# A change to a kernel

A Trainium2 kernel in Tile. Each change is traced through the code before it is run; then its result is given, and at the end why.

## The inputs

From the reference program:

~~~python
D_MODEL = 1024
BATCH = 1
SEQ = 256
DEPTH = 2
HEAD_DIM = 64
ATTN_WIDTH = D_MODEL
N_Q_HEADS = ATTN_WIDTH // HEAD_DIM
N_KV_HEADS = N_Q_HEADS // 4
Q_PER_KV = N_Q_HEADS // N_KV_HEADS
KV_WIDTH = N_KV_HEADS * HEAD_DIM
WINDOW = 128
ATTN_BLOCK = 128
D_INNER = D_MODEL
SSM_HEAD_DIM = 64
N_SSM_HEADS = D_INNER // SSM_HEAD_DIM
N_SSM_GROUPS = 2
SSM_HEADS_PER_GROUP = N_SSM_HEADS // N_SSM_GROUPS
D_STATE = 128
CONV_WIDTH = 4
CHUNK = 128
CONV_CH = D_INNER + 2 * N_SSM_GROUPS * D_STATE
MIX_WIDTH = ATTN_WIDTH + D_INNER
IN_SPLITS = tuple(int(s) for s in np.cumsum([ATTN_WIDTH, KV_WIDTH, KV_WIDTH, ATTN_WIDTH, D_INNER, CONV_CH]))
IN_WIDTH = IN_SPLITS[-1] + N_SSM_HEADS
DEEPNORM_ALPHA = (2.0 * DEPTH) ** 0.25
DEEPNORM_BETA = (8.0 * DEPTH) ** -0.25
LN_EPS = 1e-5
RMS_EPS = 1e-5
DEPTH_2 = 1
GRID_W = 64
EPS = 1e-6
D_CONV = 1024
CONV_WIDTH_2 = 3
N_HEADS = 8
N_KV_HEADS_2 = 2
HEAD_DIM_2 = 128
AXIS_DIM = HEAD_DIM_2 // 2
ROPE_THETA = 10000.0
Q_BLOCK = 128
def setup_inputs(seed=0):
    out = dict(first_inputs(seed))
    for name, value in second_inputs(seed + 1).items():
        if name != "x":
            out[name + "_2"] = value
    for name, value in third_inputs(seed + 2).items():
        if name != "x":
            out[name + "_3"] = value
    return out
def setup_inputs(seed=0):
    import zlib
    import numpy as np
    out = dict(_drawn_inputs(seed))
    spreads = {}
    factors = {'conv_b': 3.544,
     'ssm_norm_w': 3.882,
     'sinks': 4.005,
     'q_norm_g_2': 8.0,
     'k_norm_g_2': 8.0,
     'b_ada_3': 7.264,
     'norm_w_3': 7.271,
     'q_lora_norm_w_3': 8.0,
     'kv_lora_norm_w_3': 8.0,
     'w_uq_3': 3.139,
     'qn_nope_a_3': 8.0,
     'qn_rope_a_3': 8.0,
     'kn_nope_a_3': 8.0,
     'kn_rope_a_3': 8.0,
     'qn_b_3': 8.0,
     'kn_b_3': 8.0}
    for name, (base, spread) in spreads.items():
        noise = np.random.default_rng([zlib.crc32(name.encode()), seed]).standard_normal(out[name].shape)
        drawn = base * np.exp(spread * noise) if base else spread * noise
        out[name] = __import__('jax').numpy.asarray(drawn.astype(out[name].dtype))
    for name, factor in factors.items():
        out[name] = (out[name] * factor).astype(out[name].dtype)
    return out
~~~

## The kernel

This version passes the check below. Parts that the changes do not touch are left out, as marked.

~~~python
import math
from contextlib import ExitStack
from itertools import chain, cycle, islice, zip_longest
import numpy as np
import concourse.bass as bass
import concourse.tile as tile
from concourse import mybir
F32 = mybir.dt.float32
F32R = mybir.dt.float32r
I32 = mybir.dt.int32
AF = mybir.ActivationFunctionType
ALU = mybir.AluOpType
AX = mybir.AxisListType.X
PSUM = bass.MemoryType.PSUM
P = 128
T = 256
D = 1024
NT = T // P
NK = D // P
ALPHA = 4.0 ** 0.25
NEG = 1.0e30
GR = 2048
def _perm_attn():
    cols = []
    for gp in range(2):
        for i in range(4):
            for p in range(2):
                h = 4 * (2 * gp + p) + i
                cols += range(64 * h, 64 * h + 64)
    return np.array(cols)
PERM_ATTN = _perm_attn()
PERM_ROPE = np.concatenate([np.arange(0, 128, 2), np.arange(1, 128, 2)])
class Packer:
    def __init__(self):
        self.parts, self.off, self.kt, self.at = [], {}, {}, 0
# ... lines 36 to 49 left out
    def array(self):
        return np.concatenate(self.parts)
class Cols:
    def __init__(self):
        self.parts, self.off, self.n = [], {}, 0
    def add(self, name, v):
        v = np.asarray(v)
        a = v.reshape(-1, P).T
        self.off[name] = (self.n, a.shape[1])
        self.parts.append(a)
        self.n += a.shape[1]
    def array(self):
        return np.ascontiguousarray(np.concatenate(self.parts, axis=1))
class Rows:
    def __init__(self):
        self.parts, self.off, self.n = [], {}, 0
    def add(self, name, v):
        v = np.asarray(v).reshape(-1)
        self.off[name] = (self.n, v.size)
        self.parts.append(v)
        self.n += v.size
    def array(self):
        return np.ascontiguousarray(np.concatenate(self.parts or [np.zeros(1, np.float32)]))[None, :]
def consts():
    f = np.float32
    i = np.arange(P)
    c = Cols()
    c.parts.append(np.eye(P, dtype=f)); c.off["ident"] = (c.n, P); c.n += P
# ... lines 78 to 85 left out
    c.parts.append(np.tile(np.arange(32, dtype=f), (P, 1))); c.off["iota"] = (c.n, 32); c.n += 32
# ... lines 87 to 90 left out
def pack_block1(L, a):
    f = lambda n: np.asarray(a[n])
    w_in, w_out = f("w_in"), f("w_out")
    for l in range(2):
        w = w_in[l]
        q, k, v, za, zs, xbc, dt = np.split(w, np.cumsum([1024, 256, 256, 1024, 1024, 1536]), axis=1)
        L.pk.add(f"q{l}", q[:, PERM_ATTN], 8, 256)
        L.pk.add(f"k{l}", k, 8, 256)
        L.pk.add(f"v{l}", np.concatenate([v, dt], axis=1), 3, 272)
        L.pk.add(f"bc{l}", xbc[:, 1024:], 8, 256)
        L.pk.add(f"xs{l}", xbc[:, :1024], 8, 256)
# ... lines 102 to 117 left out
def pack_block2(L, a):
    f = lambda n: np.asarray(a[n + "_2"])[0]
    w = f("w_in")
    cb, cc, cx, q, k, v, gc, ga = np.split(w, np.cumsum([1024, 1024, 1024, 1024, 256, 256, 1024]), axis=1)
    hp = lambda m: m.reshape(m.shape[0], -1, P)[:, :, PERM_ROPE].reshape(m.shape[0], -1)
    L.pk.add("mq", hp(q), 8, 256)
    L.pk.add("mkv", np.concatenate([hp(k), v], axis=1), 4, 512)
    for i in range(4):
        s = slice(256 * i, 256 * i + 256)
        L.pk.add(f"mcc{i}", cc[:, s], 8, 256)
        L.pk.add(f"mcx{i}", cx[:, s], 8, 256)
        L.pk.add(f"mcb{i}", cb[:, s], 8, 256)
    L.pk.add("mgc", gc, 8, 256)
    L.pk.add("mga", ga, 8, 256)
    L.pk.add("mco", f("w_conv_out"), 8, 256)
    L.pk.add("mao", f("w_attn_out"), 8, 256)
    L.pk.add("mo", f("w_o"), 2, 1024)
    L.cols.add("n1g", f("norm1_g"))
    L.cols.add("n2g", f("norm2_g"))
# ... lines 137 to 148 left out
    tab = np.concatenate([rot, np.tile(np.cos(ang), (2, 1)), np.tile(np.sin(ang), (2, 1))], axis=1)
# ... lines 150 to 153 left out
    w2 = f("w2").reshape(16, 2, 2, 4, P, D).transpose(0, 3, 1, 4, 2, 5)
    wm = np.empty((16, 24, P, GR), np.float32)
    wm[:, 0:16:2] = w1.reshape(16, 8, P, GR)
    wm[:, 1:16:2] = w3.reshape(16, 8, P, GR)
    wm[:, 16:] = w2.reshape(16, 8, P, GR)
    L.big["wm"] = wm
def pack_block3(L, a):
    f = lambda n: np.asarray(a[n + "_3"])
    w = f("w_in")[0]
    cq, ckv, kr, ga, qb, kb, vb, fb, gb, ma, mb = np.split(
        w, np.cumsum([384, 256, 32, 512, 512, 512, 512, 8, 512, 1024]), axis=1)
    L.pk.add("ada", f("w_ada")[0], 4, 512)
    L.pk.add("kvf", np.concatenate([kr, fb, kb, vb], axis=1), 4, 356)
    L.pk.add("lora", np.concatenate([cq, ckv], axis=1), 8, 256)
    L.pk.add("ga3", ga, 8, 256)
    L.pk.add("qb", qb, 8, 256)
    L.pk.add("gb3", gb, 8, 256)
    L.pk.add("ma3", ma, 8, 256)
    L.pk.add("mb3", mb, 8, 256)
    L.pk.add("uq", f("w_uq")[0], 3, 512)
    L.pk.add("ukv", f("w_ukv")[0], 2, 512)
    L.pk.add("bra", f("w_branch_a")[0], 4, 512)
    L.pk.add("brb", f("w_branch_b")[0], 4, 512)
    L.pk.add("out3", f("w_out")[0], 2, 1024)
    one = np.ones(64, np.float32)
    L.cols.add("nw3", f("norm_w")[0])
    L.cols.add("qlw", f("q_lora_norm_w")[0])
    L.cols.add("kvlw", f("kv_lora_norm_w")[0])
    L.cols.add("qnb", np.tile(f("qn_b")[0], 2))
    L.cols.add("knb", np.tile(f("kn_b")[0], 2))
# ... lines 184 to 186 left out
    L.rows.add("bf", f("b_f")[0])
    L.rows.add("qnr", f("qn_rope_a")[0])
    L.rows.add("knr", f("kn_rope_a")[0])
    L.big["bada"] = np.ascontiguousarray(f("b_ada")[0].reshape(6, 512))
    L.big["posn"] = np.ascontiguousarray(f("positions")[0].reshape(NT, P).T)
    i = np.arange(P)
    j = np.arange(2 * P)
    z = np.float32(0)
    q = np.concatenate([np.where(i[None, :] // 64 <= i[:, None] // 64, z, np.float32(-NEG)),
                        np.where(j[None, :] // 64 <= (i[:, None] + P) // 64, z, np.float32(-NEG)),
                        np.where(i[None, :] <= i[:, None], z, np.float32(NEG)),
                        np.where(j[None, :] <= i[:, None] + P, z, np.float32(NEG))], axis=1)
    L.big["mask3"] = np.ascontiguousarray(q.astype(np.float32))
    sel = np.zeros((P, P), np.float32)
    sel[[0, 1, 32, 64, 96]] = 1.0
    half = np.zeros((P, 2), np.float32)
    half[:64, 0] = 1.0
    half[64:, 1] = 1.0
    inv = np.float32(10000.0) ** (-np.arange(0, 32, 2, dtype=np.float32) / np.float32(32))
    L.big["ada_c"] = np.ascontiguousarray(np.concatenate([sel, half, np.tile(inv, (P, 1))], axis=1).astype(np.float32))
class Net:
    def __init__(self, tc, L, ap, ctx, tags, raw_bufs=4, half_bufs=3, ahead=2):
        self.tc, self.nc, self.L, self.ap = tc, tc.nc, L, ap
        self.const = ctx.enter_context(tc.tile_pool(name="const", bufs=1))
        self.act = ctx.enter_context(tc.tile_pool(name="act", bufs=1))
        self.ps = ctx.enter_context(tc.tile_pool(name="ps", bufs=1, space=PSUM))
        self.tags, self.raw_bufs, self.half_bufs, self.ahead = tags, raw_bufs, half_bufs, ahead
        self.stream = "n"
        self.back = iter(())
        self.extra = {}
        self.lagn = 2
        self.moe_stream([], ["raw"])
        nc = self.nc
        n = L.cst.n
        self.cst = self.const.tile([P, n], F32, name="cst")
        self.colt = self.const.tile([P, L.cols.n], F32, name="colt")
        nr = max(1, L.rows.n)
        self.rowt = self.const.tile([P, nr], F32, name="rowt")
        self.ident = self.c("ident")
        self.ones = self.c("ones")
    def consts(self):
        nc, ap = self.nc, self.ap
        nc.sync.dma_start(self.cst, ap["cst"])
        nc.sync.dma_start(self.colt, ap["cols"])
        nc.sync.dma_start(self.rowt, ap["rows"].to_broadcast([P, self.rowt.shape[1]]))
    def cut(self, t, shape):
        n = int(np.prod(shape[1:]))
        t = t[:, :n]
        if len(shape) == 3:
            t = t.rearrange("p (a b) -> p a b", a=shape[1])
        elif len(shape) == 4:
            t = t.rearrange("p (a b c) -> p a b c", a=shape[1], b=shape[2])
        return t
    def sm(self, shape, name, dt=F32):
        n = int(np.prod(shape[1:]))
        for size, bufs in ((16, 12), (64, 10 if self.stream == "s" else 4), (160, 1)):
            if n <= size:
                return self.cut(self.act.tile([P, size], dt, name=name, tag=f"{self.stream}{size}", bufs=bufs), shape)
        raise ValueError(shape)
    def tl(self, tag, shape, name, dt=F32):
        size, bufs = self.tags[tag]
        return self.cut(self.act.tile([P, size], dt, name=name, tag=tag, bufs=bufs), shape)
    def a8(self, name, tag, dt=F32):
        return self.slot(tag, name, dt)
    def c(self, name):
        o, n = self.L.cst.off[name]
        return self.cst[:, o:o + n]
    def col(self, name):
        o, n = self.L.cols.off[name]
        return self.colt[:, o:o + n]
    def row(self, name):
        o, n = self.L.rows.off[name]
        return self.rowt[:, o:o + n]
    def mm(self, name="mm"):
        return self.ps.tile([P, 512], F32, name=name, tag="mm", bufs=3)
    def aux(self, name="aux"):
        return self.ps.tile([P, 512], F32, name=name, tag="aux", bufs=3)
    def po(self, name="o"):
        return self.ps.tile([P, 512], F32, name=name, tag="o", bufs=2)
    def slot(self, tag, name, dt=F32):
        bufs = {"raw": self.raw_bufs, "half": self.half_bufs}.get(tag, 1)
        return self.act.tile([P, GR], dt, name=name, tag=tag, bufs=bufs)
    def raw(self, off, n):
        t = self.slot("raw", "raw")
        src = bass.AP(tensor=self.ap["wd"].tensor, offset=self.ap["wd"].offset + off, ap=[[n, P], [1, n]])
        self.nc.sync.dma_start(t[:, :n], src)
        return t
    def plan(self, names):
        self.todo = self.halves(names)
        self.order = []
    def halves(self, names):
        nc = self.nc
        for name in names:
            extra = list(self.extra.get(name, ()))
            left = self.count(name)
            for off, k0, nk, c0, ncol in self.L.pk.off[name]:
                t = self.raw(off, nk * ncol)
                step = GR // 2 // ncol
                for s0 in range(0, nk, step):
                    s1 = min(nk, s0 + step)
                    n = (s1 - s0) * ncol
                    w = self.slot(extra.pop() if left <= len(extra) else "half", "whl", F32R)
                    left -= 1
                    hi, lo = w[:, :n], w[:, GR // 2:GR // 2 + n]
                    src = t[:, s0 * ncol:s1 * ncol]
                    nc.scalar.activation(hi, src, AF.Copy)
                    nc.vector.tensor_tensor(lo, src, hi.bitcast(F32), op=ALU.subtract)
                    v = lambda x: x.rearrange("p (k c) -> p k c", k=s1 - s0)
                    yield name, (k0 + s0, s1 - s0, c0, ncol, v(hi), v(lo))
    def prepare(self, n):
        for _ in range(n):
            nxt = next(self.todo, None)
            if nxt is not None:
                self.order.append(nxt)
    def count(self, name):
        return sum(-(-nk // (GR // 2 // ncol)) for _, _, nk, _, ncol in self.L.pk.off[name])
    def weights(self, name):
        for _ in range(self.count(name)):
            self.prepare(self.ahead + 1 - len(self.order))
            got, item = self.order.pop(0)
            assert got == name, (got, name)
            yield item
            next(self.back, None)
    def dense_f(self, name, x, evict, side=iter(()), every=1):
        nc = self.nc
# ... lines 312 to 314 left out
        for i, (k0, nk, c0, ncol, wh, wl) in enumerate(self.weights(name)):
# ... lines 316 to 332 left out
            if (i + 1) % every == 0:
                next(side, None)
    def dense_t(self, name, x, nkt, evict, head=0, tail=0, done=None, side=iter(())):
        ps = {}
        parts = []
        total = self.count(name)
        for i, part in enumerate(self.weights(name)):
            parts.append(part)
            next(side, None)
            if i + 1 < head or total - tail < i + 1 < total:
                continue
            if len(parts) == 1:
                self.rows_part(parts, range(NT), x, nkt, evict, ps)
            else:
                for t in range(NT):
                    self.rows_part(parts, (t,), x, nkt, evict, ps)
                    if done and i + 1 == total:
                        done(t)
            parts = []
    def rows_part(self, parts, tiles, x, nkt, evict, ps):
        nc = self.nc
        for k0, nk, c0, ncol, wh, wl in parts:
            step = min(512, ncol)
            for kk in range(nk):
                kt = k0 + kk
                xh, xl = x(kt)
                for t in tiles:
                    ts = slice(t * P, t * P + P)
                    for j in range(0, ncol, step):
# ... lines 362 to 366 left out
                        js = slice(j, j + n)
                        first, last = kt == 0, kt == nkt - 1
                        nc.tensor.matmul(o, xh[:, ts], wh[:, kk, js], start=first, stop=False, skip_group_check=True)
                        nc.tensor.matmul(o, xh[:, ts], wl[:, kk, js], start=False, stop=False, skip_group_check=True)
                        nc.tensor.matmul(o, xl[:, ts], wh[:, kk, js], start=False, stop=last, skip_group_check=True)
                        if last:
                            evict(o, t, c, n)
    def both(self, *gens):
        for _ in zip_longest(*gens):
            yield
    def lag(self, n):
        work, now = [], [0]
        def push(f):
            work.append((now[0] + n, f))
        def steps():
            while True:
                now[0] += 1
                while work and work[0][0] <= now[0]:
                    work.pop(0)[1]()
                yield
        def flush():
            while work:
                work.pop(0)[1]()
        return push, steps(), flush
    def drain(self, gen):
        for _ in gen:
            pass
    def kt(self, t):
        return t.rearrange("p (k t) -> p k t", t=T)
    def rstd(self, v, shape, name):
        V = self.nc.vector
        y = self.sm(shape, name + "y")
        t = self.sm(shape, name + "t")
        V.tensor_scalar(t.bitcast(I32), v.bitcast(I32), 1, None, op0=ALU.logical_shift_right)
        V.tensor_scalar(y.bitcast(I32), t.bitcast(I32), -1.0, float(0x5F3759DF), op0=ALU.mult, op1=ALU.add)
        for _ in range(3):
            V.tensor_tensor(t, y, y, op=ALU.mult)
            V.scalar_tensor_tensor(t, t, -0.5, v, op0=ALU.mult, op1=ALU.mult)
            V.scalar_tensor_tensor(y, t, 1.5, y, op0=ALU.add, op1=ALU.mult)
        return y
# ... lines 407 to 419 left out
    def cols_of(self, rows, evict):
        for k in range(0, NK, 4):
            pv = self.aux().rearrange("p (j q) -> p j q", j=4)
            for j in range(4):
                self.nc.tensor.transpose(pv[:, j], rows[:, (k + j) * P:(k + j + 1) * P], self.ident)
            evict(pv, k)
    def x_tile(self, rows, t, x, gain, bias=None):
        nc, V = self.nc, self.nc.vector
        xh, xl = x
        ts = slice(t * P, t * P + P)
        def ev(pv, k):
            y = None if bias is None else self.tl("ev", [P, 4, P], "xy")
            for j in range(4):
                f = k + j
                g = gain[:, f:f + 1]
                if bias is None:
                    nc.scalar.activation(xh[:, f, ts], pv[:, j], AF.Copy, scale=g)
                    V.scalar_tensor_tensor(xl[:, f, ts], pv[:, j], g, xh[:, f, ts].bitcast(F32), op0=ALU.mult,
                                           op1=ALU.subtract)
                else:
                    V.tensor_scalar(y[:, j], pv[:, j], g, bias[:, f:f + 1], op0=ALU.mult, op1=ALU.add)
            if bias is not None:
                self.split(xh[:, k:k + 4, ts], xl[:, k:k + 4, ts], y)
        self.cols_of(rows, ev)
    def new_x(self):
        return self.kt(self.a8("xh", "X", F32R)), self.kt(self.a8("xl", "Y", F32R))
    def rms_tile(self, rows, u):
        nc, V = self.nc, self.nc.vector
        ss = self.sm([P, 1], "rmss")
        nc.scalar.activation(u, rows, AF.Square, accum_out=ss)
        V.tensor_scalar(ss, ss, 1.0 / D, 1e-6, op0=ALU.mult, op1=ALU.add)
        V.tensor_scalar(u, rows, self.rstd(ss, [P, 1], "rms"), None, op0=ALU.mult)
    def split(self, hi, lo, src, eng=None):
        self.nc.scalar.activation(hi, src, AF.Copy)
        (eng or self.nc.vector).tensor_tensor(lo, src, hi.bitcast(F32), op=ALU.subtract)
    def silu2(self, dst, src, z):
        self.nc.scalar.activation(src, z, AF.Tanh, scale=0.5)
        self.nc.vector.scalar_tensor_tensor(dst, src, 1.0, z, op0=ALU.add, op1=ALU.mult)
    def layer1(self, l, h, x, pre, nxt):
        nc = self.nc
        V = nc.vector
        col, row = self.col, self.row
        S2 = [P, 2, T]
        xk = lambda kt: (x[0][:, kt], x[1][:, kt])
        vt = self.tl("vt", S2, "vt")
        dtr = self.sm([P, NT, 16], "dtr")
        def ev_v(ps, t, c0, n):
            nc.scalar.activation(vt[:, t], ps[:, 0:256], AF.Copy)
            V.tensor_tensor(dtr[:, t], ps[:, 256:272], row(f"dtb{l}"), op=ALU.add)
# ... lines 469 to 511 left out
        def ev_o(ps, t, c0, n):
            V.scalar_tensor_tensor(h[:, t, c0:c0 + n], h[:, t, c0:c0 + n], ALPHA, ps, op0=ALU.mult, op1=ALU.add)
        xo = lambda kt: (sh[:, kt], sl[:, kt]) if kt < 8 else (ah[:, kt - 8], al[:, kt - 8])
        def done(t):
            self.stream = "n"
            st = self.sm([P, 2, 6], "bnst")
            mv = self.sm([P, 2], "bnmv")
            ve = self.sm([P, 1], "bnve")
            for j in range(2):
                V.bn_stats(st[:, j], h[:, t, j * 512:(j + 1) * 512])
            V.bn_aggr(mv, st)
            V.tensor_scalar(ve, mv[:, 1:2], 1e-5, None, op0=ALU.add)
            rs = self.rstd(ve, [P, 1], "ln")
            V.tensor_scalar(h[:, t], h[:, t], mv[:, 0:1], rs, op0=ALU.subtract, op1=ALU.mult)
            nxt(t)
        pre()
        self.dense_t(f"wo{l}", xo, 16, ev_o, tail=self.half_bufs + len(self.extra.get(f"wo{l}", ())), done=done)
    def attention1(self, l, qT, kT, vt, oT):
# ... lines 530 to 535 left out
        KS = ((0, slice(0, 128)), (1, slice(128, 384)))
# ... lines 537 to 632 left out
    def ssd_decays(self, acs, bcT, M4, Cs):
        nc, V = self.nc, self.nc.vector
        U = self.c("U")
# ... lines 636 to 643 left out
        for hq in range(4):
            M = M4[hq // 2][:, hq % 2]
# ... lines 646 to 661 left out
    def ssd(self, l, steps, M4, Cs, xsT, bcT):
# ... lines 663 to 689 left out
        for hq in range(4):
            M = M4[hq // 2][:, hq % 2]
# ... lines 692 to 735 left out
    def block1(self, h):
# ... lines 737 to 745 left out
        for l in range(2):
# ... lines 747 to 751 left out
            def pre():
                for i in range(2):
                    gb.append(self.tl("b4", [P, D], "gb"))
                    nc.gpsimd.dma_start(gb[i], self.ap["lngb"][l:l + 1, i * D:(i + 1) * D].to_broadcast([P, D]))
                new.append(self.new_x())
            def nxt(t):
                if l == 0:
                    self.x_tile(h[:, t], t, new[0], self.col("lng0"), self.col("lnb0"))
                E = nc.gpsimd if l == 0 else V
                E.tensor_tensor(h[:, t], h[:, t], gb[0], op=ALU.mult)
                E.tensor_tensor(h[:, t], h[:, t], gb[1], op=ALU.add)
                if l == 1:
                    u = self.tl("s4", [P, D], "un")
                    self.rms_tile(h[:, t], u)
                    self.x_tile(u, t, new[0], self.col("n1g"))
            self.layer1(l, h, x, pre, nxt)
            x = new[0]
        return x
    def mixer(self, h, x, done):
        nc, V = self.nc, self.nc.vector
        col = self.col
# ... lines 773 to 780 left out
        def rope(dst, src):
            ps = self.aux()
            nc.tensor.matmul(ps, rot, src, start=True, stop=True)
            r = self.tl("at", S2, "rp")
            V.tensor_tensor(r, ps.rearrange("p (m t) -> p m t", m=2), sinT[:, None, :].to_broadcast(S2), op=ALU.mult)
            V.tensor_tensor(dst, src, cosT[:, None, :].to_broadcast(S2), op=ALU.mult)
            V.tensor_tensor(dst, dst, r, op=ALU.add)
        def ev_kv(ps, t, c0, n):
            nc.scalar.activation(kr[:, t], ps[:, 0:256], AF.Copy)
            nc.scalar.activation(vt[:, t], ps[:, 256:512], AF.Copy)
# ... lines 791 to 816 left out
            def rest():
                for j in range(2):
                    for t in range(NT):
                        c = 8 * t + m + j
                        nc.tensor.matmul(pq[:, c:c + 1], sq[:, j, t * P:t * P + P], self.ones[:, 0:1], start=True,
                                         stop=True)
                rope(qT[:, m:m + 2], q1)
# ... lines 824 to 840 left out
            def ev_cc(ps, m):
                nc.scalar.activation(cc, ps, AF.Copy)
            def ev_cx(ps, m):
                V.memset(u[:, :, 0:1], 0.0)
                V.memset(u[:, :, T + 1:T + 2], 0.0)
                V.tensor_tensor(u[:, :, 1:T + 1], ps, cc, op=ALU.mult)
                for j in range(2):
                    f = m0 + j
                    w = [col(f"mcw{k}")[:, f:f + 1] for k in range(3)]
                    V.tensor_scalar(acc[:, j], u[:, j, 1:T + 1], w[1], None, op0=ALU.mult)
                    V.scalar_tensor_tensor(acc[:, j], u[:, j, 0:T], w[0], acc[:, j], op0=ALU.mult, op1=ALU.add)
                    V.scalar_tensor_tensor(acc[:, j], u[:, j, 2:T + 2], w[2], acc[:, j], op0=ALU.mult, op1=ALU.add)
            def ev_cb(ps, m):
                V.tensor_tensor(acc, ps, acc, op=ALU.mult)
                self.split(ch[:, m0:m0 + 2], cl[:, m0:m0 + 2], acc)
# ... lines 856 to 863 left out
        self.dense_f("mco", (ch, cl), lambda ps, m: V.scalar_tensor_tensor(gc[:, m:m + 2], gc[:, m:m + 2], 1.0, ps,
                                                                           op0=ALU.add, op1=ALU.mult))
        self.fetch(2)
        def ev_ao(ps, m):
            ms = slice(m, m + 2)
            V.scalar_tensor_tensor(ga[:, ms], ga[:, ms], 1.0, ps, op0=ALU.add, op1=ALU.mult)
            V.tensor_tensor(gc[:, ms], gc[:, ms], ga[:, ms], op=ALU.add)
            nc.scalar.activation(mh[:, ms], gc[:, ms], AF.Copy, scale=0.5)
            V.scalar_tensor_tensor(ml[:, ms], gc[:, ms], 0.5, mh[:, ms].bitcast(F32), op0=ALU.mult, op1=ALU.subtract)
        self.dense_f("mao", (ah, al), ev_ao)
        self.fetch(4)
        self.dense_t("mo", lambda kt: (mh[:, kt], ml[:, kt]), NK,
                     lambda ps, t, c0, n: V.tensor_tensor(h[:, t, c0:c0 + n], h[:, t, c0:c0 + n], ps, op=ALU.add),
                     tail=self.half_bufs, done=done)
    def attention2(self, qT, kT, vt, sc, ah, al):
        nc, V = self.nc, self.nc.vector
# ... lines 880 to 915 left out
    def first_max(self, x, mx, shape, name):
        V = self.nc.vector
        n = shape[2]
        iota = self.c("iota")[:, None, :n].to_broadcast(shape)
        c = self.sm(shape, name + "c")
        i = self.sm(shape[:2], name + "i")
        V.tensor_tensor(c, x, mx[:, :, None].to_broadcast(shape), op=ALU.is_lt)
        V.scalar_tensor_tensor(c, c, 64.0, iota, op0=ALU.mult, op1=ALU.add)
        V.tensor_reduce(i, c, axis=AX, op=ALU.min)
        V.tensor_tensor(c, iota, i[:, :, None].to_broadcast(shape), op=ALU.is_equal)
        return c
    def route_start(self):
        wr = self.tl("bcT", [P, NK, 72], "wr")
        self.nc.gpsimd.dma_start(wr, self.ap["wr"])
        return wr, self.tl("at", [P, NT, 72], "lg")
    def route_tile(self, u, t, wr, lg):
        nc = self.nc
        pl = self.aux("pl")
        def ev(pv, k):
            y = self.tl("ev", [P, 4, P], "uT")
            for j in range(4):
                f = k + j
                nc.scalar.activation(y[:, j], pv[:, j], AF.Copy, scale=self.col("n2g")[:, f:f + 1])
                nc.tensor.matmul(pl[:, :72], y[:, j], wr[:, f], start=f == 0, stop=f == NK - 1)
        self.cols_of(u, ev)
        nc.vector.tensor_copy(lg[:, t], pl[:, :72])
    def route(self, lg):
        nc, V = self.nc, self.nc.vector
        self.stream = "s"
        s8 = [P, NT, 8]
        b8 = lambda x: x[:, :, None].to_broadcast(s8)
        gl = lg[:, :, 0:8]
        gm = self.sm([P, NT], "gm")
        V.tensor_reduce(gm, gl, axis=AX, op=ALU.max)
# ... lines 950 to 958 left out
        for t in range(NT):
            V.tensor_tensor(e4[:, t], lg[:, t, 8:72].rearrange("p (g e) -> p g e", g=8),
                            og[:, t, :, None].to_broadcast([P, 8, 8]), op=ALU.mult)
            V.tensor_reduce(sel[:, t], e4[:, t].rearrange("p g e -> p e g"), axis=AX, op=ALU.add)
# ... lines 963 to 983 left out
        A = self.tl("at", [P, NT, 64], "A")
        Wt = self.const.tile([P, NT, 64], F32, name="Wt")
# ... lines 986 to 996 left out
        pos = self.const.tile([P, NT, 64], F32, name="pos")
# ... lines 998 to 1002 left out
    def moe_group(self, u, pos4, w4, load, h, ytag="s4", done=None):
        nc, V = self.nc, self.nc.vector
        S = self.tl("ev", [P, NT, 4, 32], "S")
        W = self.tl("ev", [P, NT, 4, 32], "W")
# ... lines 1007 to 1029 left out
        for k in range(NK):
            for w, ps in ((0, p1), (1, p3)):
                raw = [x.rearrange("p (e f) -> p e f", e=2) for x in load(2 * k + w)]
                for e in range(4):
                    es = slice(32 * e, 32 * e + 32)
                    nc.tensor.matmul(ps[es], xg[:, k, es], raw[e // 2][:, e % 2], start=k == 0, stop=k == NK - 1, tile_position=(0, 32 * e))
        hs = self.tl("at", [P, 512], "hs")
        nc.scalar.activation(hs, p1, AF.Silu)
# ... lines 1038 to 1043 left out
        py = [self.po("py0"), self.po("py1")]
        for f in range(4):
            for q in range(2):
                raw = load(16 + 2 * f + q)
                for j in range(2):
                    e = 2 * q + j
                    es = slice(32 * e, 32 * e + 32)
                    for n in range(2):
                        nc.tensor.matmul(py[n][es], hT[:, f, es], raw[j][:, n * 512:(n + 1) * 512], start=f == 0,
                                         stop=f == 3, tile_position=(0, 32 * e))
        y = self.tl(ytag, [P, D], "y")
        for n in range(2):
            nc.scalar.activation(y[:, n * 512:(n + 1) * 512], py[n], AF.Copy)
        for t in range(NT):
            for n in range(2):
                ps = self.aux()
                ns = slice(n * 512, (n + 1) * 512)
                nc.tensor.matmul(ps, wt[:, t * P:(t + 1) * P], y[:, ns], start=True, stop=True)
                V.tensor_tensor(h[:, t, ns], h[:, t, ns], ps, op=ALU.add)
            if done:
                done(t)
    def moe_stream(self, early, ring):
        self.wm_slots = chain(early, cycle(ring))
        self.wm = []
    def fetch(self, n):
        for _ in range(n):
            g, j = divmod(len(self.wm), 24)
            t = self.slot(next(self.wm_slots), "wm")
            self.nc.sync.dma_start(t, self.ap["wm"][g, j])
            self.wm.append((t[:, :GR // 2], t[:, GR // 2:]))
    def moe_block(self, h, u, lg, done):
        pos, Wt, cnt = self.route(lg)
        self.moe_rest(u, pos, Wt, cnt, h)
        def load(g):
            def f(j):
                self.fetch(24 * g + j + 1 - len(self.wm))
                return self.wm[24 * g + j]
            return f
        for g in range(16):
            es = slice(4 * g, 4 * g + 4)
            self.stream = "n"
            self.moe_group(u, pos[:, :, es], Wt[:, :, es], load(g), h, done=done if g == 15 else None)
    def moe_rest(self, u, pos, Wt, cnt, h):
        nc, V, tc = self.nc, self.nc.vector, self.tc
        th = self.sm([P, 8], "th")
        V.tensor_scalar(th, self.c("iota")[:, 0:8], 32.0, 32.0, op0=ALU.mult, op1=ALU.add)
        V.tensor_scalar(th, th, cnt, None, op0=ALU.is_lt)
        n = self.sm([P, 1], "nr")
        V.tensor_reduce(n, th, axis=AX, op=ALU.add)
        ni = self.const.tile([P, 1], I32, name="ni")
        V.tensor_copy(ni, n)
        rounds = nc.values_load(ni[0:1, 0:1], min_val=0, max_val=7)
        pos2 = self.const.tile([P, NT, 64], F32, name="pos2")
        V.tensor_scalar(pos2, pos, -32.0, None, op0=ALU.add)
        with tc.For_i(0, rounds, 1):
            with tc.For_i(0, 16, 1) as g:
                def load(j):
                    src = self.ap["wm"][bass.ds(g, 1), j].rearrange("o p n -> (o p) n")
                    t = [self.tl("s4", [P, GR // 2], "wm") for _ in range(2)]
                    for i in range(2):
                        nc.sync.dma_start(t[i], src[:, i * (GR // 2):(i + 1) * (GR // 2)])
                    return t
                es = bass.ds(g * 4, 4)
                p4 = self.sm([P, NT, 4], "p4")
                w4 = self.sm([P, NT, 4], "w4")
                V.tensor_copy(p4, pos2[:, :, es])
                V.tensor_copy(w4, Wt[:, :, es])
                self.moe_group(u, p4, w4, load, h, "b4")
            V.tensor_scalar(pos2, pos2, -32.0, None, op0=ALU.add)
    def ada(self):
        nc, V = self.nc, self.nc.vector
        ac = self.const.tile([P, P + 2 + 16], F32, name="ada_c")
        nc.gpsimd.dma_start(ac, self.ap["ada_c"])
        sel, self.half, self.inv3 = ac[:, 0:P], ac[:, P:P + 2], ac[:, P + 2:P + 18]
        cT = self.col("c3")
        adac = self.const.tile([P, 16], F32, name="adac")
        self.gate3 = self.const.tile([P, D], F32, name="gate3")
        self.shift3 = adac[:, 0:8]
        self.wsc3 = self.const.tile([P, 8], F32, name="wsc3")
        for n in range(6):
            ps = self.mm()
            for k0 in range(2):
                off, _, nk, _, ncol = self.L.pk.off["ada"][2 * n + k0]
                raw = self.raw(off, GR).rearrange("p (k c) -> p k c", k=4)
                yield
                for j in range(4):
                    nc.tensor.matmul(ps[32 * j:32 * j + 32], cT[:, 4 * k0 + j:4 * k0 + j + 1].to_broadcast([P, 32]), raw[:, j],
                                     start=k0 == 0, stop=k0 == 1, tile_position=(0, 32 * j))
                yield
# ... lines 1133 to 1145 left out
    def tables3(self):
# ... lines 1147 to 1162 left out
        self.cs3 = self.const.tile([P, NT, 32], F32, name="cos3")
        self.sn3 = self.const.tile([P, NT, 32], F32, name="sin3")
# ... lines 1165 to 1180 left out
    def head_rstd(self, x, sq, n, name):
        nc, V = self.nc, self.nc.vector
        a, b = x.shape[1], x.shape[2]
        nc.scalar.activation(sq, x, AF.Square)
        ss = self.sm([P, a, b], name + "ss")
        V.tensor_reduce(ss, sq, axis=AX, op=ALU.add)
        V.tensor_scalar(ss, ss, 1.0 / n, 1e-6, op0=ALU.mult, op1=ALU.add)
        return self.rstd(ss, [P, a, b], name)
    def rotate3(self, dst, x, tmp, heads):
        V = self.nc.vector
        sh, s2 = [P, NT, heads, 32], [P, NT, heads, 16]
        cs, sn = self.cs3[:, :, None, :], self.sn3[:, :, None, :]
        V.tensor_tensor(tmp[:, :, :, 0:16], x[:, :, :, 16:32], sn[:, :, :, 0:16].to_broadcast(s2), op=ALU.mult)
        V.tensor_tensor(tmp[:, :, :, 16:32], x[:, :, :, 0:16], sn[:, :, :, 16:32].to_broadcast(s2), op=ALU.mult)
        V.tensor_tensor(x, x, cs.to_broadcast(sh), op=ALU.mult)
        if list(dst.shape) == sh:
            V.tensor_tensor(dst, x, tmp, op=ALU.add)
        else:
            V.tensor_tensor(x, x, tmp, op=ALU.add)
            V.tensor_copy(dst, x.to_broadcast(list(dst.shape)))
    def attend3(self, kind, qT, kT, v, gate2, yh, yl, mask, qsc=None, cum=None):
        nc, V = self.nc, self.nc.vector
        S = {}
        KS = ((0, slice(0, P)), (1, slice(P, 3 * P)))
# ... lines 1205 to 1265 left out
    def block3(self, h, x, out):
        nc, V = self.nc, self.nc.vector
        col, row = self.col, self.row
        S2 = [P, 2, T]
        xk = lambda kt: (x[0][:, kt], x[1][:, kt])
        masks = {}
        for i, (kind, tag) in enumerate((("a", "kT"), ("b", "vt"))):
# ... lines 1273 to 1277 left out
        def ev_kvf(ps, t, c0, n):
            for dst, a, b in ((krf, 0, 40), (kb, 40, 552), (vb, 552, 1064)):
                lo, hi = max(a, c0), min(b, c0 + n)
                if lo < hi:
                    nc.scalar.activation(dst[:, t, lo - a:hi - a], ps[:, lo - c0:hi - c0], AF.Copy)
        self.dense_t("kvf", xk, NK, ev_kvf, head=4)
        q8, kv8 = self.a8("qkb", "A4"), self.a8("g3", "A5")
        qbT, kbT = (q8[:, 1024 * i:1024 * i + 1024].rearrange("p (m t) -> p m t", m=4) for i in range(2))
# ... lines 1286 to 1288 left out
        def ev_qb(ps, m):
            sq = self.tl("ev", S2, "sqq")
            nc.scalar.activation(sq, ps, AF.Square)
            nc.scalar.activation(qbT[:, m:m + 2], ps, AF.Copy, scale=col("qnb"))
            def rest():
                for j in range(2):
                    for t in range(NT):
                        c = 8 * t + 2 * (m + j)
                        nc.tensor.matmul(pq[:, c:c + 2], sq[:, j, t * P:t * P + P], self.half, start=True, stop=True)
            push(rest)
        self.dense_f("qb", x, ev_qb, steps)
        lh, ll, lq = self.kt(self.a8("lh", "A0", F32R)), self.kt(self.a8("ll", "A1", F32R)), self.kt(self.a8("lq", "A2"))
        def ev_lora(ps, m):
            for j in range(ps.shape[1]):
                f = m + j
                g = col("qlw")[:, f:f + 1] if f < 3 else col("kvlw")[:, f - 3:f - 2]
                nc.scalar.activation(lq[:, f], ps[:, j], AF.Square)
                nc.scalar.activation(lh[:, f], ps[:, j], AF.Copy, scale=g)
                V.scalar_tensor_tensor(ll[:, f], ps[:, j], g, lh[:, f].bitcast(F32), op0=ALU.mult, op1=ALU.subtract)
        fox = self.fox_start(krf, kb, kbT, pq)
        self.dense_f("lora", x, ev_lora, self.both(islice(steps, 2), fox))
        flush()
        self.stream = "n"
# ... lines 1312 to 1322 left out
        self.drain(fox)
        for n, g in (("gb3", gb), ("ga3", ga)):
            self.dense_f(n, x, lambda ps, m, g=g: self.silu2(g[:, m:m + 2], self.tl("ev", S2, "zth"), ps))
        qsc, cum = self.fox
        y8 = self.a8("yb", "A6", F32R)
# ... lines 1328 to 1332 left out
        def ev_uq(ps, t, c0, n):
            nc.scalar.activation(qa[:, t].rearrange("p h d -> p (h d)")[:, c0:c0 + n], ps, AF.Copy, scale=lr[:, t:t + 1])
        def ev_ukv(ps, t, c0, n):
            pv = ps.rearrange("p (h d) -> p h d", d=P)
            h0 = c0 // P
            nc.scalar.activation(ka[:, t, h0:h0 + 4, 0:64], pv[:, :, 0:64], AF.Copy, scale=lr[:, 2 + t:3 + t])
            nc.scalar.activation(va[:, t, 64 * h0:64 * h0 + 256].rearrange("p (h d) -> p h d", d=64), pv[:, :, 64:P],
                                 AF.Copy, scale=lr[:, 2 + t:3 + t])
        self.dense_t("uq", lambda kt: (lh[:, kt], ll[:, kt]), 3, ev_uq, side=side)
        self.dense_t("ukv", lambda kt: (lh[:, 3 + kt], ll[:, 3 + kt]), 2, ev_ukv, side=side)
        qaT, kaT = self.kt(self.a8("qaT", "A0")), self.kt(self.a8("kaT", "A1"))
        ya = [None, None]
        side = chain(side, self.mla_start(qa, ka, krf, qaT, kaT))
        mb = self.kt(self.a8("mb", "A3"))
        self.dense_f("mb3", x, lambda ps, m: nc.scalar.activation(mb[:, m:m + 2], ps, AF.Tanh, scale=0.5), side)
        self.drain(side)
        ma = self.kt(self.a8("ma", "A2"))
        y8 = self.a8("ya", "A4", F32R)
        ya = [y8[:, 1024 * i:1024 * i + 1024].rearrange("p (m t) -> p m t", m=4) for i in range(2)]
        side = self.attend3("a", qaT, kaT, va, ga, *ya, masks["a"])
        self.dense_f("ma3", x, lambda ps, m: nc.scalar.activation(ma[:, m:m + 2], ps, AF.Tanh, scale=0.5), side)
        self.dense_f("brb", yb, lambda ps, m: V.scalar_tensor_tensor(mb[:, m:m + 2], mb[:, m:m + 2], 1.0, ps, op0=ALU.add,
                                                                     op1=ALU.mult), side)
        self.drain(side)
        mh, ml = self.kt(self.a8("mh", "X", F32R)), self.kt(self.a8("ml", "Y", F32R))
        def ev_a(ps, m):
            ms = slice(m, m + 2)
            V.scalar_tensor_tensor(ma[:, ms], ma[:, ms], 1.0, ps, op0=ALU.add, op1=ALU.mult)
            V.tensor_tensor(ma[:, ms], ma[:, ms], mb[:, ms], op=ALU.add)
            nc.scalar.activation(mh[:, ms], ma[:, ms], AF.Copy, scale=0.5)
            V.scalar_tensor_tensor(ml[:, ms], ma[:, ms], 0.5, mh[:, ms].bitcast(F32), op0=ALU.mult, op1=ALU.subtract)
        self.dense_f("bra", ya, ev_a)
        def ev_o(ps, t, c0, n):
            y = self.tl("ev", [P, 512], "yo")
            V.tensor_tensor(y, ps, self.gate3[:, c0:c0 + n], op=ALU.mult)
            V.tensor_tensor(h[:, t, c0:c0 + n], h[:, t, c0:c0 + n], y, op=ALU.add)
            nc.sync.dma_start(out[:, t, c0:c0 + n], h[:, t, c0:c0 + n])
        self.dense_t("out3", lambda kt: (mh[:, kt], ml[:, kt]), NK, ev_o)
    def fox_start(self, krf, kb, kbT, pq):
        nc, V = self.nc, self.nc.vector
# ... lines 1373 to 1389 left out
        U = self.c("U")
# ... lines 1391 to 1433 left out
        yield
        for xa, dst, g in ((qa, qaT, "q96"), (ka, kaT, "k96")):
            for hd in range(0, 8, 2):
                pv = self.aux().rearrange("p (m t) -> p m t", m=2)
                for j in range(2):
                    for t in range(NT):
                        nc.tensor.transpose(pv[:96, j, t * P:t * P + P], xa[:, t, hd + j], self.ident)
                nc.scalar.activation(dst[:96, hd:hd + 2], pv[:96], AF.Copy, scale=col(g)[:96])
                if hd % 4:
                    yield
def make_layout(a, blocks=(1, 2, 3)):
    L = Layout()
    L.pk, L.cols, L.rows, L.cst, L.big = Packer(), Cols(), Rows(), consts(), {}
    if 1 in blocks:
        x = np.asarray(a["x"])[0]
        L.big["xT"] = np.ascontiguousarray(x.T.reshape(NK, P, T).transpose(1, 0, 2))
        L.big["x"] = np.ascontiguousarray(x.reshape(NT, P, D).transpose(1, 0, 2))
        pack_block1(L, a)
    if 2 in blocks:
        pack_block2(L, a)
    if 3 in blocks:
        pack_block3(L, a)
    arrays = {"wd": L.pk.array(), "cols": L.cols.array(), "rows": L.rows.array(), "cst": L.cst.array(), **L.big}
    return L, arrays
TAGS = dict(kT=(512, 1), vt=(512, 1), bcT=(1024, 1), ev=(520, 6), at=(512, 6), b4=(1024, 2), s4=(1536, 2))
EXTRA = dict(wo0=("A1", "A2", "A5"), wo1=("A1", "A2", "A5"), mkv=("A0",), kvf=("A1",))
DENSE = ([f"{n}{l}" for l in range(2) for n in ("v", "bc", "xs", "k", "q", "zs", "za", "wo")]
         + ["mkv", "mq"] + [f"{n}{i}" for i in range(4) for n in ("mcc", "mcx", "mcb")] + ["mgc", "mga", "mco", "mao", "mo"]
         + ["kvf", "qb", "lora", "gb3", "ga3", "uq", "ukv", "mb3", "ma3", "brb", "bra", "out3"])
EARLY = ["A5", "A6", "A4", "A3", "A1", "A0", "half", "half", "half", "A2", "X", "raw", "raw", "raw", "raw"]
def build(tc, L, ap, out):
    with ExitStack() as ctx:
        net = Net(tc, L, ap, ctx, TAGS)
        net.extra = EXTRA
        h = net.const.tile([P, NT, D], F32, name="hres")
        net.plan(DENSE)
        x = net.block1(h)
        net.back = net.ada()
        u8 = []
        def to_route(t):
            if t == 0:
                u = net.a8("un", "Y")
                u8.extend([u[:, :D], u[:, D:]])
                u8.extend(net.route_start())
            net.rms_tile(h[:, t], u8[t])
            net.route_tile(u8[t], t, *u8[2:])
        net.moe_stream(EARLY, EARLY)
        net.mixer(h, x, to_route)
        net.drain(net.back)
        net.fetch(len(EARLY) - 6 - 4)
        net.tables3()
        x3 = []
        def to_x3(t):
            if t == 0:
                x3.extend(net.new_x())
            u = net.tl("s4", [P, D], "un")
            net.rms_tile(h[:, t], u)
            net.x_tile(u, t, x3, net.wsc3, net.shift3)
        net.moe_block(h, u8[:2], u8[3], to_x3)
        net.block3(h, x3, out)
def kernel(**inputs):
    import concourse.bacc as bacc
    from concourse.bass_utils import run_bass_kernel_spmd
    L, arrays = make_layout(inputs)
    nc = bacc.Bacc("TRN2", target_bir_lowering=False, num_devices=1)
    ap, feed = {}, {}
    for n, v in arrays.items():
        feed[f"in_{n}_dram"] = v
        ap[n] = nc.dram_tensor(f"in_{n}_dram", v.shape, mybir.dt.from_np(v.dtype), kind="ExternalInput").ap()
    out = nc.dram_tensor("out_0_dram", (P, NT, D), F32, kind="ExternalOutput").ap()
    with tile.TileContext(nc) as tc:
        build(tc, L, ap, out)
    r = run_bass_kernel_spmd(nc, [feed], core_ids=[0])
    y = np.asarray(r.results[0]["out_0_dram"])
    return np.ascontiguousarray(y.transpose(1, 0, 2)).reshape(1, T, D)
~~~

## The check

Each version is built for the chip and then run in the instruction-level simulator with its race detector on. The run must end, and the outputs must be finite and agree with the reference within bounds. A version can fail by a data race, a semaphore race, a deadlock, NaN or inf, wrong values, a read of memory that it has not written, or a refusal by the build. The simulator fills memory that was never written with NaN and refuses most reads of bytes that still belong to an earlier tile. Tile gives a tile its slot at its first write; tiles of one tag take their slots in the order in which the code first writes them, while other ready work may be reordered; a deadlock over slots is found when the kernel is built. The race detector takes semaphore waits and drains, with what follows from them, as order. Queue order serves between TensorE's matmuls and transposes, except in the row-tile case below; on another engine it does not order a compute instruction's write after an earlier compute instruction's read, whatever the distance. It also counts as data races, when nothing orders them, two engines on one PSUM bank and 32-partition quadrant, reads included; two matmuls from different row tiles of one tiling mode into one bank and quadrant; and two Pool instructions in which different Q7 cores both read or both write the same 16 partitions, the cores being counted from each operand's start partition. A wait on an engine's compute instruction covers its earlier compute instructions. Most reads of SBUF or PSUM bytes last written under another tensor's name are refused, padding included.

## Change 1, to the kernel above

~~~diff
--- before.py
+++ after.py
@@ -211,6 +211,7 @@
         self.act = ctx.enter_context(tc.tile_pool(name="act", bufs=1))
         self.ps = ctx.enter_context(tc.tile_pool(name="ps", bufs=1, space=PSUM))
         self.tags, self.raw_bufs, self.half_bufs, self.ahead = tags, raw_bufs, half_bufs, ahead
+        self.rings = {n: cycle([f"{n}{i}" for i in range(m)]) for n, m in (("raw", raw_bufs), ("half", half_bufs))}
         self.stream = "n"
         self.back = iter(())
         self.extra = {}
@@ -264,8 +265,9 @@
     def po(self, name="o"):
         return self.ps.tile([P, 512], F32, name=name, tag="o", bufs=2)
     def slot(self, tag, name, dt=F32):
-        bufs = {"raw": self.raw_bufs, "half": self.half_bufs}.get(tag, 1)
-        return self.act.tile([P, GR], dt, name=name, tag=tag, bufs=bufs)
+        if tag in self.rings:
+            tag = next(self.rings[tag])
+        return self.act.tile([P, GR], dt, name=name, tag=tag, bufs=1)
     def raw(self, off, n):
         t = self.slot("raw", "raw")
         src = bass.AP(tensor=self.ap["wd"].tensor, offset=self.ap["wd"].offset + off, ap=[[n, P], [1, n]])
~~~

### Trace

1. Hunks in order.
   - `__init__` gains `self.rings`, two endless cycles: `raw0..raw3` (raw_bufs 4) and `half0..half2` (half_bufs 3).
   - `slot` turns the tags "raw" and "half" into the next name of the ring, and every tile is made with `bufs=1`. It touches `raw`, `halves`, `fetch` and `a8`. Other tags kept a default of 1 before, so they are unaltered. No semaphore, bank, shape or index expression is edited.

2. Space. Before: 4 + 3 slots of GR = 2048 fp32, 8 KiB each. After: seven tags of one slot each, the same 56 KiB. `self.rings` is set before any call to `slot`; `moe_stream([], ["raw"])` in `__init__` only stores names. Nothing is refused here.

3. What the edit means for allocation. Before, the fourth "half" tile could take whichever of three slots was released first. Now tile n+3 must take the slot of tile n. Question: is any "half" or "raw" tile held much longer than those that follow it?

4. "raw" in `halves`. `t = self.raw(off, nk * ncol)` is read by the activation and the subtract of each half and is then dead. `ada` takes raw tiles between them and its matmuls read them soon after. Four tiles in ring order are consumed about in that order, so a fixed rotation only costs overlap.

5. "half" in the dense stream, first trips. `self.prepare(self.ahead + 1 - len(self.order))` with ahead = 2 fills order to three, then one is popped. Tiles 0, 1, 2 take half0, half1, half2; tile 3 takes half0 after the matmuls of tile 0. In `wo0`, `tail=self.half_bufs + len(...)` = 6 holds three ring tiles and three extras A1, A2, A5, so the three ring tiles have distinct names. That closes.

6. `kvf` with `head=4`. Four parts are grouped with three half slots. Part 3 needs the slot of part 0, whose last reader is the t = 1 matmul of part 0. That matmul does not depend on part 3, and ready work may move ahead, so the oldest slot is freed. This closes under rotation too.

7. The end of `mo`. `DENSE` has "kvf" directly after "mo". On the last trip of `weights("mo")`, order holds two items and `prepare(1)` makes a third: last mo, kvf0, kvf1. kvf is packed 4 k-tiles by 356 columns, so `step = 1024 // 356` = 2 and kvf0 and kvf1 are the two halves of the first raw tile. The extra A1 goes only to the last item (`left <= len(extra)`), so both take "half". Call their names half_a and half_(a+1). The pair stays in `self.order` until `self.dense_t("kvf", xk, NK, ev_kvf, head=4)` in `block3`, after the whole MoE.

8. MoE requests. The mixer does `fetch(2)` and `fetch(4)`: wm 0..5 in A5, A6, A4, A3, A1, A0. Then `net.fetch(len(EARLY) - 6 - 4)` = 5 takes half, half, half, A2, X. No other "half" call lies between: `ada` takes only raw. So wm6 gets half_(a+2), wm7 gets half_a and wm8 gets half_(a+1).

9. Does the release of half_a come? wm7's DMA is its first write and must wait for kvf0's readers. Those are kvf matmuls with `xh, xl = x(kt)` from x3. x3 is written by `net.x_tile(u, t, x3, ...)` in `to_x3`, called as `done` only for g == 15, after h has received the groups' sums. Group 0 calls load(7), and its matmuls read wm7. The cycle: wm7 DMA → group 0 → group 15 and `to_x3` → x3 → kvf0 matmul → release of half_a → wm7 DMA.

10. Does the old code have the same cycle? There the kvf pair held two of three shared slots, and wm6, wm7, wm8 took the remaining slot in turn, each released by a group 0 matmul. That has no dependence on block3. The difference is exactly the fixed name.

11. Middle and last trips. wm 15 + 6 and onward would meet the same held names each cycle of 15; the first is already blocked. The raw names at wm 11..14 are free of kvf, whose raw tile is fully split after kvf1. No reordering helps: kvf0's write precedes wm7's in code under one tag, and every other link is a data dependence.

12. Left out: `moe_group` lines 1007 to 1029, `block3` lines 1273 to 1277 and the packer. The printed loads, held order and x3 writes decide the cycle without them.

13. Forecast: the rotation pins wm7 to the slot holding kvf0 across the MoE. The wait can never be met, on every schedule, and the build should find the slot deadlock before any value is computed.

Verdict before the run: it deadlocks (chance of passing: 4 in 100).

### Result

The version deadlocked.

~~~text
DeadlockException: Deadlock detected!
Tile wm_7343 (needed by I-7344, InstDMACopy from kernel.py::1074) is waiting for a slot of tag 'half0' of pool 'act' (bufs=1); all of that tag's slots are held by whl_7197.
Tile wm_7345 (needed by I-7346, InstDMACopy from kernel.py::1074) is waiting for a slot of tag 'half1' of pool 'act' (bufs=1); all of that tag's slots are held by whl_7200.
Tile wm_7998 (needed by I-7999, InstDMACopy from kernel.py::1074) is waiting for a slot of tag 'A2' of pool 'act' (bufs=1); all of that tag's slots are held by wm_7347.
Tile wm_8004 (needed by I-8005, InstDMACopy from kernel.py::1074) is waiting for a slot of tag 'X' of pool 'act' (bufs=1); all of that tag's slots are held by wm_7349.
Tile wm_8010 (needed by I-8011, InstDMACopy from kernel.py::1074) is waiting for a slot of tag 'raw3' of pool 'act' (bufs=1); all of that tag's slots are held by wm_7853.
Tile wm_8016 (needed by I-8017, InstDMACopy from kernel.py::1074) is waiting for a slot of tag 'raw0' of pool 'act' (bufs=1); all of that tag's slots are held by wm_7859.
Tile wm_8022 (needed by I-8023, InstDMACopy from kernel.py::1074) is waiting for a slot of tag 'raw1' of pool 'act' (bufs=1); all of that tag's slots are held by wm_7865.
Tile wm_8028 (needed by I-8029, InstDMACopy from kernel.py::1074) is waiting for a slot of tag 'raw2' of pool 'act' (bufs=1); all of that tag's slots are held by wm_7871.
Tile wm_8034 (needed by I-8035, InstDMACopy from kernel.py::1074) is waiting for a slot of tag 'A5' of pool 'act' (bufs=1); all of that tag's slots are held by wm_7877.
Tile wm_8040 (needed by I-8041, InstDMACopy from kernel.py::1074) is waiting for a slot of tag 'A6' of pool 'act' (bufs=1); all of that tag's slots are held by wm_7895.
Tile wm_8046 (needed by I-8047, InstDMACopy from kernel.py::1074) is waiting for a slot of tag 'A4' of pool 'act' (bufs=1); all of that tag's slots are held by wm_7901.
[cut]
~~~

## Trying a fix

Steps 7 to 9 found it: whl_7197 and whl_7200 are kvf0 and kvf1 in half0 and half1; wm_7343 and wm_7345 are wm7 and wm8. A repair must keep the MoE requests on half2, the name that this pair leaves free, without turning the ring.

~~~diff
--- before.py
+++ after.py
@@ -1463,5 +1463,5 @@
          + ["mkv", "mq"] + [f"{n}{i}" for i in range(4) for n in ("mcc", "mcx", "mcb")] + ["mgc", "mga", "mco", "mao", "mo"]
          + ["kvf", "qb", "lora", "gb3", "ga3", "uq", "ukv", "mb3", "ma3", "brb", "bra", "out3"])
-EARLY = ["A5", "A6", "A4", "A3", "A1", "A0", "half", "half", "half", "A2", "X", "raw", "raw", "raw", "raw"]
+EARLY = ["A5", "A6", "A4", "A3", "A1", "A0", "half2", "half2", "half2", "A2", "X", "raw", "raw", "raw", "raw"]
 def build(tc, L, ap, out):
     with ExitStack() as ctx:
~~~

wm6, wm7 and wm8 share half2 in turn, each released by group 0 matmuls, as in the passing kernel. The ring stands still during the MoE, so kvf2 takes half2 next and kvf3 takes half0 after kvf0's matmuls. Space stays at seven slots, 56 KiB. The fixed name depends on the ring's phase, which the message confirms. A later deadlock in block3 could have been hidden, but its grouped parts appear releasable. Chance of passing: 90 in 100.

The patched version passed the check.

The pass confirms that, with wm6 to wm8 on half2, nothing the deadlock hid fails; it was not run on a chip. The patch cures the fault. It gives up rotation for those MoE tiles and ties `EARLY` to the ring's phase: a change in how many ring tiles are made before kvf could call for another name there. The cause's "must keep the MoE requests on half2" is too strong: names that kvf does not hold, such as A2, avoid this cycle too.

## Why change 1 failed

The rule that decides the case is that a tile made under a one-slot tag waits for the one tile already on that name, however many other slots are free. It comes from `tag = next(self.rings[tag])` with `bufs=1`. In the kernel before change 1 all three slots shared one tag, so wm6, wm7 and wm8 could pass in turn through the slot that kvf did not hold.

On a chip. The build stops while the instructions are being ordered, so no program exists and nothing reaches a chip.

The trace in hindsight. The forecast was right, and by the real cause. Steps 7 to 9 decided it: the prefetched kvf pair, the ring positions of wm6 to wm8, and the path back through `to_x3`.

Step 11 is false where "wm 15 + 6 and onward would meet the same held names". wm21 takes half2, the name wm6 had and kvf does not hold; wm22 and wm23 take half0 and half1. This leaves the verdict untouched.

Step 6's conclusion for `head=4` was not settled by the first run. The patched version keeps the rotation there and passed, which bears it out.

To carry over. When a shared tag of several slots becomes a rotation of one-slot tags, find any tile held across a long phase and check whether a later tile on its name is needed before the held tile's last readers can run.
